# A change to a kernel

A Trainium2 kernel in raw Bass. Each change is traced through the code before it is run; then its result is given, and at the end why.

## The inputs

From the reference program:

~~~python
D_MODEL = 1024
BATCH = 1
SEQ = 256
DEPTH = 1
D_MIX = D_MODEL
EPS = 1e-6
NEG = -1e30
FORCE = 1e6
F_FLOOR = 1e-30
NSA_HEADS = 8
NSA_KV_GROUPS = 2
NSA_HD = 64
CMP_LEN = 32
CMP_STRIDE = 16
CMP_HID = 256
SEL_BLOCK = 64
SEL_TOPK = 16
SEL_QBLOCK = 32
WINDOW = 512
WIN_QBLOCK = 128
HG_HEADS = 4
HG_DK = 128
HG_DV = 128
HG_CHUNK = 64
D_FF = 2752
NSA_WIDTH = NSA_HEADS * NSA_HD
HG_WIDTH = HG_HEADS * HG_DV
KV_W = NSA_KV_GROUPS * NSA_HD
IN_SIZES = (NSA_WIDTH, KV_W, KV_W, KV_W, KV_W, KV_W, KV_W, NSA_HEADS * 3,
            HG_HEADS * HG_DK, HG_HEADS * HG_DK, HG_WIDTH, HG_WIDTH)
IN_COLS = sum(IN_SIZES)
IN_SPLITS = tuple(int(v) for v in np.cumsum(IN_SIZES)[:-1])
DEPTH_2 = 2
N_A = DEPTH_2 // 2
N_B = DEPTH_2 - N_A
PLE_DIM = 256
FOX_HEADS = 16
FOX_HEAD_DIM = D_MODEL // FOX_HEADS
FOX_IN = 3 * D_MODEL + FOX_HEADS
FOX_GATE_BIAS = 3.0
MLA_HEADS = 16
QK_NOPE_DIM = 128
QK_ROPE_DIM = 64
V_HEAD_DIM = 128
Q_LORA_RANK = 384
KV_LORA_RANK = 256
ROPE_THETA = 10000.0
def setup_inputs(seed=0):
    out = dict(first_inputs(seed))
    for name, value in second_inputs(seed + 1).items():
        if name != "x":
            out[name + "_2"] = value
    return out
def setup_inputs(seed=0):
    import zlib
    import numpy as np
    out = dict(_drawn_inputs(seed))
    spreads = {}
    factors = {'ffn1_norm': 5.764,
     'mix_norm': 4.595,
     'cmp_pos_k': 8.0,
     'cmp_pos_v': 22.148,
     'hgrn_out_norm': 7.341,
     'ffn2_norm': 8.0,
     'final_norm': 2.926,
     'ple_b_gate_2': 8.0,
     'fox_b_f_2': 44.448,
     'mla_q_norm_2': 8.0,
     'kv_norm_2': 8.0}
    for name, (base, spread) in spreads.items():
        noise = np.random.default_rng([zlib.crc32(name.encode()), seed]).standard_normal(out[name].shape)
        drawn = base * np.exp(spread * noise) if base else spread * noise
        out[name] = __import__('jax').numpy.asarray(drawn.astype(out[name].dtype))
    for name, factor in factors.items():
        out[name] = (out[name] * factor).astype(out[name].dtype)
    return out
~~~

## The kernel

This version passes the check below. Parts that the changes do not touch are left out, as marked.

~~~python
from contextlib import ExitStack
import numpy as np
import concourse.bass as bass
from concourse import mybir
F32 = mybir.dt.float32
F32R = mybir.dt.float32r
ALU = mybir.AluOpType
ACTF = mybir.ActivationFunctionType
AX_X = mybir.AxisListType.X
P = 128
SEQ = 256
TB = SEQ // P
D = 1024
KD = D // P
RMS_EPS = 1e-6
# ... lines 16 to 18 left out
FF_TILES = 22
GU = KD * 2 * P
FF_COLS = GU + D
# ... lines 22 to 31 left out
HG = 4
# ... lines 33 to 37 left out
FOX_H = 16
# ... lines 39 to 42 left out
CHUNK = 3072
# ... lines 44 to 83 left out
    def wait_ge(self, sem, value):
        if value > self.seen.get(id(sem), 0):
            self.engine.wait_ge(sem, value)
            self.seen[id(sem)] = value
# ... lines 88 to 99 left out
        self.pieces = list(zip(cuts, cuts[1:]))
# ... lines 101 to 103 left out
def weight_stream(t):
# ... lines 105 to 119 left out
    chunks, first = [], {}
# ... lines 121 to 124 left out
        first[name] = len(chunks)
# ... lines 126 to 135 left out
    hi = lo = pool = 0
# ... lines 137 to 143 left out
        c.pair = len(split) % 2
        c.before = split[-2] if len(split) >= 2 else None
# ... lines 146 to 156 left out
FFN = ("ffn_a", "ffn_b", "ffn_c", "ffn_d", "ffn_e", "ffn_f")
FFN_NORM = (1, 3, 4, 6, 8, 10)
N_TURNED = 11
def build(nc, t, out):
    with ExitStack() as ctx:
# ... lines 162 to 166 left out
        chunks, first = weight_stream(t)
        w_landed = [sem(f"w_landed_{i}") for i in range(RAW_SLOTS)]
        x_landed = [sem(f"x_landed_{b}") for b in range(TB)]
# ... lines 170 to 176 left out
        acc_made, added, squared, rooted, normed, turned, xT_hi_made, xT_lo_made, x_scaled = (
            sem(n) for n in ("acc_made", "added", "squared", "rooted", "normed", "turned", "xT_hi_made", "xT_lo_made",
                             "x_scaled"))
        minus_half_made, mean_made = sem("minus_half_made"), sem("mean_made")
        gate_up_made, silu_made, h_made, h_hi_made, h_lo_made, down_made = (
            sem(n) for n in ("gate_up_made", "silu_made", "h_made", "h_hi_made", "h_lo_made", "down_made"))
        act_own, dve_own = Own(act, sem("act_own")), Own(dve, sem("dve_own"))
        raw = [sb(f"w_raw{i}", [P, CHUNK]) for i in range(RAW_SLOTS)]
        w_hi = [sb(f"w_hi{i}", [P, CHUNK], F32R) for i in range(2)]
        w_lo = [sb(f"w_lo{i}", [P, CHUNK], F32R) for i in range(2)]
        x = sb("x", [P, TB, D])
        xn = sb("xn", [P, TB, D])
        xT_hi = sb("xT_hi", [P, KD, SEQ], F32R)
        xT_lo = sb("xT_lo", [P, KD, SEQ], F32R)
        gains = sb("gains", [P, 2 * D + CH])
        const = sb("const", [P, N_CONST])
        sig = [sb(f"ff_silu{i}", [P, SEQ]) for i in range(2)]
        hT_hi = [sb(f"hT_hi{i}", [P, SEQ], F32R) for i in range(2)]
        hT_lo = [sb(f"hT_lo{i}", [P, SEQ], F32R) for i in range(2)]
# ... lines 196 to 200 left out
        small = sb("small", [P, 64])
        psum = [ctx.enter_context(nc.psum_tensor(f"bank{i}", [P, 512], F32)) for i in range(8)]
# ... lines 203 to 212 left out
        def freed(i, upto):
            c = chunks[i]
            at = i - first[c.name]
# ... lines 216 to 223 left out
                "nsa_a": (mix_tile, 3), "nsa_b": (mix_tile, 6), "hg_fq": (mix_tile, 8 + 2 * at),
                "hg_g": (mix_tile, 16 + 2 * at), "nsa_v": (mix_tile, 20), "nsa_c": (mix_tile, 22),
                "hg_v": (mix_tile, 24 + 2 * at), "w_out1": (out_used, 1 + at), "w_out2": (acc_made, 8),
                "fox_f": (fox_tile, 1), "fox_v": (fox_tile, 3 + 2 * at), "fox_qk": (fox_tile, 11 + 2 * at),
# ... lines 228 to 233 left out
        def split_hi(i, piece):
# ... lines 235 to 239 left out
            nc.scalar.activation(w_hi[c.pair][:, a:b], raw[c.slot][:, a:b], ACTF.Copy).then_inc(w_hi_made, 1)
# ... lines 241 to 253 left out
        def wait_split(line, i, a=0, b=CHUNK):
            c = chunks[i]
            for j, (p, q) in enumerate(c.pieces):
                if p < b and q > a:
                    if j < c.by_pool:
                        line.wait_ge(w_lo_pool_made, c.pool_at[j])
                    else:
                        line.wait_ge(w_lo_made, c.lo_at[j])
        def feature_major(o, hi, lo, col, k_tiles, a_hi, a_lo, ks):
            last = 3 * k_tiles - 1
            n = 3 * ks[0]
            for k in ks:
                c = slice(col(k), col(k) + P)
                for w, a in ((hi, a_hi), (hi, a_lo), (lo, a_hi)):
                    ins = nc.tensor.matmul(o, w[:, c], a[:, k, :], start=(n == 0), stop=(n == last))
                    n += 1
            return ins
        def token_major(o, hi, lo, col, width, ks, a_hi, a_lo, b, first_k, last_k):
            n = 0
            for j, k in enumerate(ks):
                c = slice(col(j), col(j) + width)
                for a, w in ((a_hi, hi), (a_lo, hi), (a_hi, lo)):
                    ins = nc.tensor.matmul(o, a(k)[:, tok_of(b)], w[:, c], start=(first_k and n == 0),
                                           stop=(last_k and n == 3 * len(ks) - 1))
                    n += 1
# ... lines 279 to 331 stand in the diff
                wait_split(pe, i)
                ks = list(range(c * per, min(c * per + per, k_tiles)))
                for b in range(TB):
                    for half in range(2):
                        ins = token_major(psum[2 * b + half][:, :], w_hi[chunks[i].pair], w_lo[chunks[i].pair],
                                          lambda j: D * j + 512 * half, 512, ks, a_hi, a_lo, b, c == 0, i == todo[-1])
                        if i == todo[-1]:
                            ins.then_inc(signal or acc_made, 1)
                if i != todo[-1]:
                    ins.then_inc(out_used, 1)
        def pe_features(i, tiles, signal, a_hi=None, a_lo=None, k_tiles=KD, n=None, col=None):
            hi, lo = w_hi[chunks[i].pair], w_lo[chunks[i].pair]
            wait_split(pe, i)
            for j, (o, free) in enumerate(tiles):
                pe.wait_ge(*free)
                feature_major(o, hi, lo, col or (lambda k: (len(tiles) * k + j) * P), k_tiles, a_hi or xT_hi, a_lo or xT_lo,
                              range(k_tiles)).then_inc(signal, 1)
        def pe_tokens(i, width, tiles, signal):
            wait_split(pe, i)
            for b, (o, free) in enumerate(tiles):
                pe.wait_ge(*free)
                token_major(o, w_hi[chunks[i].pair], w_lo[chunks[i].pair], lambda k: width * k, width, range(KD),
# ... lines 354 to 366 stand in the diff
                ins.then_inc(squared, 1)
        def turned_views(n, p):
            b, k0 = p % 2, p // 2 * 4
            bank = psum[4 + 2 * b + p // 2]
            return [z[:, k0:k0 + 4, tok_of(b)] for z in (xT_hi, xT_lo)] + [bank[:, :].rearrange("p (k t) -> p k t", t=P)]
        def act_turn(n):
            for p in range(4):
                hi, _, got = turned_views(n, p)
                act.wait_ge(turned, 4 * n + p + 1)
                nc.scalar.activation(hi, got, ACTF.Copy).then_inc(xT_hi_made, 1)
        def act_scale(n):
            act.wait_ge(turned, 4 * n + 4)
            nc.scalar.activation(x[:, :, :], x[:, :, :], ACTF.Copy, scale=ALPHA).then_inc(x_scaled, 1)
        def act_ffn(f, behind):
            at, n0 = first[FFN[f]], FF_TILES * f
            def activate(i):
                s = i % 2
# ... lines 384 to 390 stand in the diff
                nc.scalar.activation(hT_hi[s][:, :], sig[s][:, :], ACTF.Copy).then_inc(h_hi_made, 1)
            split_hi(at, len(chunks[at].pieces) - 1)
            for i in range(FF_TILES):
                if i + 1 < FF_TILES:
                    split_hi(at + i + 1, 0)
                    split_hi(at + i + 1, 1)
                    activate(i)
                    split_hi(at + i + 1, 2)
                else:
                    for piece in range(behind):
                        split_hi(at + FF_TILES, piece)
                    activate(i)
        def act_split(i, a=0, b=None):
            for piece in range(a, len(chunks[i].pieces) if b is None else b):
                split_hi(i, piece)
        def dve_mean(n, b, eps):
            dve.wait_ge(squared, 2 * n + b + 1)
            m = dve_own.step(nc.vector.tensor_scalar(rstd[:, b:b + 1], square_sums[:, b, 0:1], 1.0 / D, eps, ALU.mult, ALU.add))
# ... lines 409 to 411 left out
        def dve_add(n, b, scale):
            for half in range(2):
                xs = x[:, b, half_of(half)]
                dve.wait_ge(acc_made, 4 * (n - 1) + 2 * b + half + 1)
                if n >= 4:
                    dve.wait_ge(x_scaled, n - 3)
                nc.vector.scalar_tensor_tensor(xs, psum[2 * b + half][:, :], scale, xs, ALU.mult, ALU.add,
                                               accum_out=row_sums[:, b, half:half + 1]).then_inc(added, 1)
        def dve_minus_mean(n, b):
            dve.wait_ge(added, 4 * (n - 1) + 2 * b + 2)
            m = dve_own.step(nc.vector.tensor_scalar(minus_mean[:, b:b + 1], row_sums[:, b, 0:1], -1.0 / D, None, ALU.mult))
            dve_own.wait(m)
            nc.vector.scalar_tensor_tensor(minus_mean[:, b:b + 1], row_sums[:, b, 1:2], -1.0 / D, minus_mean[:, b:b + 1],
                                           ALU.mult, ALU.add).then_inc(mean_made, 1)
# ... lines 426 to 430 left out
        def dve_ln_apply(n, b, c):
            xb = x[:, b, c]
            dve.wait_ge(gains_landed, 16 * (n + 1))
            dve.wait_ge(mean_made, 2 * (n - 4) + b + 1)
            dve.wait_ge(squared, 2 * n + b + 1)
            m = dve_own.step(nc.vector.scalar_tensor_tensor(xb, xb, minus_mean[:, b:b + 1], gains[:, c], ALU.add, ALU.mult))
            dve.wait_ge(rooted, 2 * n + b + 1)
            dve_own.wait(m)
            nc.vector.scalar_tensor_tensor(xb, xb, rstd[:, b:b + 1], gains[:, D + c.start:D + c.stop],
                                           ALU.mult, ALU.add).then_inc(normed, 1)
        def dve_turn(n, apply, eps):
            def low(p):
                hi, lo, got = turned_views(n, p)
                dve.wait_ge(xT_hi_made, 4 * n + p + 1)
                nc.vector.tensor_tensor(lo, got, hi.bitcast(F32), ALU.subtract).then_inc(xT_lo_made, 1)
            for p in range(4):
                b, k0 = p % 2, p // 2 * 4
                if p < 2:
                    dve_mean(n, b, eps)
                apply(n, b, slice(k0 * P, (k0 + 4) * P))
                if p >= 1:
                    low(p - 1)
            low(3)
        def dve_ffn(f, behind):
            at, n0 = first[FFN[f]], FF_TILES * f
            def activate(i):
                s = i % 2
                up = psum[3 if i == 0 else 4 + i % 4]
                dve.wait_ge(silu_made, n0 + i + 1)
                nc.vector.tensor_tensor(sig[s][:, :], sig[s][:, :], up[:, SEQ:2 * SEQ], ALU.mult).then_inc(h_made, 1)
                dve.wait_ge(h_hi_made, n0 + i + 1)
                nc.vector.tensor_tensor(hT_lo[s][:, :], sig[s][:, :], hT_hi[s][:, :].bitcast(F32),
                                        ALU.subtract).then_inc(h_lo_made, 1)
            split_lo(at, len(chunks[at].pieces) - 1)
            for i in range(FF_TILES):
                if i + 1 < FF_TILES:
                    split_lo(at + i + 1, 0)
                    split_lo(at + i + 1, 1)
                    activate(i)
                    split_lo(at + i + 1, 2)
                else:
                    for piece in range(behind):
                        split_lo(at + FF_TILES, piece)
                    activate(i)
        def dve_split(i, a=0, b=None):
            for piece in range(a, len(chunks[i].pieces) if b is None else b):
                split_lo(i, piece)
# ... lines 478 to 483 left out
        mix_tile, mix_copied, mix_mul = sem("mix_tile"), sem("mix_copied"), sem("mix_mul")
# ... lines 485 to 532 left out
        area = [raw[chunks[first["scratch"] + i].slot] for i in range(3)]
# ... lines 534 to 543 left out
        aT = [sig[0][:, i * P:(i + 1) * P] for i in range(2)]
        keT = [sig[1][:, i * P:(i + 1) * P] for i in range(2)]
        units = [(h, b) for h in range(HG) for b in range(TB)]
        STEPS = len(units)
        n_cmp = GROUPS * NB
        branches = [((s1[z], 0), (s0[z], 2), (sc[z], 4)) for z in range(2)]
        def states_done(u, half):
            return 15 * (u // 2) + (12 if u % 2 else 4) + (4 - u % 2 if half else 0)
        KEYS, SCORE1, SCORE0, VALUE, OUT_T, PAIRS, OUTPUT, WEIGHT1, WEIGHT0 = range(9)
        def bank_in(k, part):
            return psum[(0, 1, 2, 3, 4, 7)[(9 * k + part) % 6]]
# ... lines 555 to 569 stand in the diff
                bank = 4 + 2 * (h % 2)
                pe_features(first["hg_fq"] + h, [
                    (psum[bank][:, 0:SEQ], (mix_copied, (4, 6, 7, 9)[h])),
                    (psum[bank + 1][:, 0:SEQ], ((mix_copied, 5), none, (mix_mul, 1), (mix_mul, 2))[h])], mix_tile)
            pe_tokens(first["hg_g"], SEQ, [(psum[4][:, 0:SEQ], (mix_copied, 11)), (psum[5][:, 0:SEQ], (mix_mul, 3))], mix_tile)
            pe_tokens(first["hg_g"] + 1, SEQ, [(psum[6][:, 0:SEQ], (mix_copied, 13)), (psum[7][:, 0:SEQ], (mix_mul, 4))], mix_tile)
            pe_tokens(first["nsa_v"], VSW, [(psum[4][:, 0:VSW], (mix_mul, 5)), (psum[5][:, 0:VSW], (mix_mul, 6))], mix_tile)
            for kv in range(2):
                pe.wait_ge(mix_copied, kv + 1)
                for part in range(2):
                    c = chunks[first["cmp_w1"] + 2 * kv + part]
# ... lines 581 to 587 left out
            pe_features(first["nsa_c"], [(psum[6][:, 0:SEQ], (mix_mul, 7)), (psum[7][:, 0:SEQ], (mix_mul, 8))], mix_tile)
            pe_tokens(first["hg_v"], SEQ, [(psum[4][:, 0:SEQ], (mix_copied, 19)), (psum[5][:, 0:SEQ], (mix_copied, 20))], mix_tile)
# ... lines 590 to 709 left out
        def act_mixer():
            act_split(first["nsa_a"], 2)
            act_split(first["nsa_b"])
            for kv in range(2):
                act.wait_ge(mix_tile, kv + 1)
# ... lines 715 to 721 left out
            act.wait_ge(mix_tile, 3)
            nc.scalar.activation(keys[:, 0, :], psum[2][:, 0:SEQ], ACTF.Copy, scale=1.0).then_inc(mix_copied, 1)
            act.wait_ge(lb_diff_made, 1)
            nc.scalar.activation(lbt[:, HG:2 * HG], lbt[:, 0:HG], ACTF.Exp).then_inc(lb_exp_made, 1)
            act_split(first["hg_fq"])
            act.wait_ge(mix_tile, 4)
            nc.scalar.activation(keys[:, 1, :], psum[4][:, 0:SEQ], ACTF.Copy, scale=1.0).then_inc(mix_copied, 1)
            for j in range(2):
                act.wait_ge(mix_tile, 5 + j)
                nc.scalar.activation(q[:, j, :], psum[5 + j][:, 0:SEQ], ACTF.Copy, scale=HD ** -0.5).then_inc(mix_copied, 1)
            for h in range(HG):
                bank = 4 + 2 * (h % 2)
                act_split(first["hg_fq"] + h + 1)
                act.wait_ge(mix_tile, 7 + 2 * h)
                nc.scalar.activation(exp_b[:, h, :], psum[bank][:, 0:SEQ], ACTF.Sigmoid)
                nc.scalar.activation(hk[:, h, :], psum[bank][:, 0:SEQ], ACTF.Sigmoid, scale=-1.0).then_inc(mix_copied, 1)
                act.wait_ge(mix_tile, 8 + 2 * h)
                nc.scalar.activation(hq[:, h, :], psum[bank + 1][:, 0:SEQ], ACTF.Sigmoid).then_inc(mix_copied, 1)
            for half in range(2):
                act_split(first["hg_g"] + half + 1)
                for b in range(TB):
                    act.wait_ge(mix_tile, 15 + 2 * half + b)
                    nc.scalar.activation(hg[:, b, half * SEQ:(half + 1) * SEQ], psum[4 + 2 * half + b][:, 0:SEQ],
                                         ACTF.Sigmoid).then_inc(mix_copied, 1)
            for b in range(TB):
                act.wait_ge(mix_tile, 19 + b)
# ... lines 748 to 769 left out
            for j in (2, 3):
                act.wait_ge(mix_tile, 19 + j)
                nc.scalar.activation(q[:, j, :], psum[4 + j][:, 0:SEQ], ACTF.Copy, scale=HD ** -0.5).then_inc(mix_copied, 1)
            act_split(first["hg_v"] + 1)
            for half in range(2):
                for b in range(TB):
                    act.wait_ge(mix_tile, 23 + 2 * half + b)
# ... lines 777 to 799 left out
            def output_hi(u):
                h, b = units[u]
                act.wait_ge(hg_out_turned, u + 1)
                nc.scalar.activation(oT_hi[:, KD - HG + h, tok_of(b)], bank_in(u + 2, OUT_T)[:, 0:P], ACTF.Copy).then_inc(hg_hi_made, 1)
# ... lines 804 to 837 left out
        def dve_mixer():
# ... lines 839 to 863 left out
            for h in range(HG):
                bank = 4 + 2 * (h % 2)
                dve_split(first["hg_fq"] + h + 1)
                dve.wait_ge(mix_copied, 8 + 2 * h)
                nc.vector.tensor_tensor(hq[:, h, :], hq[:, h, :], psum[bank + 1][:, 0:SEQ], ALU.mult).then_inc(mix_mul, 1)
# ... lines 869 to 932 left out
            def gate_output(u):
# ... lines 934 to 936 left out
                nc.vector.tensor_scalar(rms[z][:, :], ssq[z][:, :], 1.0 / P, RMS_EPS, ALU.mult, ALU.add).then_inc(ms_made, 1)
# ... lines 938 to 1097 left out
        def dve_value_lo(lo, hi, o, a):
            dve.wait_ge(att_hi, a + 1)
            nc.vector.tensor_tensor(lo, o, hi.bitcast(F32), ALU.subtract).then_inc(att_lo, 1)
        fox_tile, fox_f_made, fox_v_made, fox_qk_made = (sem(n) for n in ("fox_tile", "fox_f_made", "fox_v_made", "fox_qk_made"))
        ones_made, log_made, cum_made, neg_made, cum_turned, q_cum_made, key_bias_made = (
            sem(n) for n in ("ones_made", "log_made", "cum_made", "neg_made", "cum_turned", "q_cum_made", "key_bias_made"))
        with ExitStack() as scope:
            def ft(name, shape, dt=F32):
                return sb("fox_" + name, shape, dt, scope)
            fox_hi, fox_lo = ft("oT_hi", [P, KD, SEQ], F32R), ft("oT_lo", [P, KD, SEQ], F32R)
            fox_q = [ft(f"q{i}", [P, SEQ]) for i in range(2)]
            fox_k = [ft(f"k{i}", [P, SEQ]) for i in range(2)]
            z_f, ones, cum, spare = (ft(n, [FOX_H, SEQ]) for n in ("f", "ones", "cum", "spare"))
            k_cum = ft("k_cum", [P, FOX_H * SEQ])
            q_cum = ft("q_cum", [P, TB, FOX_H])
            key_bias = [ft(f"bias{i}", [P, 3 * P]) for i in range(2)]
            fox_s = [ft(f"s{i}", [P, 3 * P]) for i in range(3)]
            fox_pT = [ft(f"pT{i}", [P, 3 * P]) for i in range(2)]
            fox_nm = [ft(f"nm{i}", [P, 2]) for i in range(3)]
            fox_sums = [ft(f"sums{i}", [P, 2]) for i in range(3)]
        N_PAIRS = FOX_H // 2
# ... lines 1119 to 1127 stand in the diff
            pe.wait_ge(cum_made, 1)
            for b in range(TB):
                ins = nc.tensor.transpose(psum[5][:, b * FOX_H:(b + 1) * FOX_H], cum[:, tok_of(b)], ident[0:FOX_H, 0:FOX_H])
            ins.then_inc(cum_turned, 1)
            pe_tokens(first["fox_v"] + 2, SEQ, tiles((fox_v_made, 3), (fox_v_made, 4)), fox_tile)
            pe_tokens(first["fox_v"] + 3, SEQ, tiles((fox_v_made, 5), (fox_v_made, 6)), fox_tile)
            def project(p, part):
# ... lines 1135 to 1140 left out
                feature_major(psum[6 + part][:, 0:SEQ], w_hi[chunks[i].pair], w_lo[chunks[i].pair], lambda k: (2 * k + part) * P,
                              KD, xT_hi, xT_lo, range(KD)).then_inc(fox_tile, 1)
# ... lines 1143 to 1151 left out
            for h in range(FOX_H + 3):
                if h < FOX_H:
# ... lines 1154 to 1156 left out
                if 2 <= h < FOX_H + 2:
                    pe_turn_weights(fox_s[(h - 2) % 3], h - 2)
                if h >= 3:
                    if h == 3:
                        pe.wait_ge(q_cum_made, 1)
                    pe_values(psum[4 + (h - 3) % 2][fox_rows(h - 3), 0:SEQ], lambda b: xn[:, b, (h - 3) * 64:(h - 2) * 64],
                              fox_pT[(h - 3) % 2], h - 3)
            pe.wait_ge(att_lo, FOX_H)
            pe_out(("fox_o1", "fox_o2"), lambda k: fox_hi[:, k, :], lambda k: fox_lo[:, k, :], KD, 3)
        def act_fox():
            def copy_values(i):
                for b in range(TB):
                    act.wait_ge(fox_tile, 2 + 2 * i + b)
                    nc.scalar.activation(xn[:, b, i * SEQ:(i + 1) * SEQ], psum[7 - b][:, 0:SEQ], ACTF.Copy).then_inc(fox_v_made, 1)
# ... lines 1171 to 1177 stand in the diff
            act_own.wait(act_own.step(nc.scalar.activation(spare[:, :], z_f[:, :], ACTF.Abs)))
            act_own.wait(act_own.step(nc.scalar.activation(spare[:, :], spare[:, :], ACTF.Exp, scale=-1.0)))
            nc.scalar.activation(spare[:, :], spare[:, :], ACTF.Ln, bias=1.0).then_inc(log_made, 1)
            act_split(first["fox_v"] + 2)
            copy_values(1)
            act_split(first["fox_v"] + 3)
            copy_values(2)
            act_split(first["fox_qk"])
            copy_values(3)
            act_split(first["fox_qk"] + 1)
            def copy_projected(p, part):
                dst, scale = ((fox_q, 64 ** -0.5), (fox_k, 1.0))[part]
                act.wait_ge(fox_tile, 10 + 2 * p + part)
# ... lines 1191 to 1195 left out
            for h in range(FOX_H + 3):
                if h < FOX_H:
                    act_softmax(fox_s[h % 3], fox_nm[h % 3], fox_sums[h % 3], 1.0, h)
                nxt = h // 2 + 1
                if nxt < N_PAIRS:
                    act_split(first["fox_qk"] + nxt + 1, h % 2 * 2, h % 2 * 2 + 2)
# ... lines 1202 to 1210 left out
        def dve_fox():
# ... lines 1212 to 1214 left out
            dve_own.wait(dve_own.step(nc.vector.scalar_tensor_tensor(z_f[:, :], z_f[:, :], 0.0, spare[:, :], ALU.min, ALU.subtract)))
            dve.wait_ge(ones_made, 1)
            nc.vector.tensor_tensor_scan(cum[:, :], ones[:, :], z_f[:, :], 0.0, ALU.mult, ALU.add).then_inc(cum_made, 1)
# ... lines 1218 to 1221 left out
            nc.vector.tensor_copy(q_cum[:, :, :].rearrange("p b h -> p (b h)"), psum[5][:, 0:TB * FOX_H]).then_inc(q_cum_made, 1)
# ... lines 1223 to 1284 left out
        def lat_views(j):
            b = j % 2
            n, hi, lo = ((kk, ckv_hi, ckv_lo), (kq, cq_hi, cq_lo))[j // 2]
            bank = psum[(6 if j < 2 else 4) + b]
            return n, hi[:, :, tok_of(b)], lo[:, :, tok_of(b)], bank[:, 0:n * P].rearrange("p (k t) -> p k t", t=P), bank
        def mla_out(h):
            hi, lo = (xT_hi, xT_lo) if h < KD else (o2_hi, o2_lo)
            return hi[:, h % KD, :], lo[:, h % KD, :]
        def pe_shared_kv():
            pe.wait_ge(added, 4 * 7 + 4)
            none = (mla_tile, 0)
            pe_tokens(first["kv_down1"], KL, [(psum[b][:, 0:KL], none) for b in range(TB)], mla_tile)
            pe_features(first["kv_down2"], [(psum[2 + j][:, 0:SEQ], none) for j in range(2)], mla_tile)
        def pe_mla():
            wait_xT(8, range(KD))
            none = (mla_tile, 0)
            pe_tokens(first["mla_dq"], QL, [(psum[4 + b][:, 0:QL], none) for b in range(TB)], mla_tile)
            for j in range(2 * TB):
                n, _, _, _, bank = lat_views(j)
# ... lines 1304 to 1329 left out
            def scores(h):
                j, z = h % 2, h // 2 % 2
                rows = slice(64 * j, 64 * j + 64)
                bank = psum[h % 2]
# ... lines 1334 to 1362 left out
        def act_latents(js):
            for j in js:
                src, dst, _, tile = latents[j]
                act.wait_ge(mla_tile, tile)
                nc.scalar.activation(dst, src, ACTF.Square, accum_out=lat_stat[:, j, 0:1]).then_inc(lat_squared, 1)
        def act_mla():
# ... lines 1369 to 1371 left out
            for j in range(2 * TB):
                _, hi, _, got, _ = lat_views(j)
                act.wait_ge(lat_turned, j + 1)
                nc.scalar.activation(hi, got, ACTF.Copy).then_inc(lat_hi, 1)
            act_split(first["mla_up"] + 1)
            def copied(dst, bank, width, tile, free):
                act.wait_ge(mla_tile, tile)
                act.wait_ge(*free)
                nc.scalar.activation(dst, psum[bank][:, 0:width], ACTF.Copy).then_inc(mla_copied, 1)
# ... lines 1381 to 1413 left out
        def dve_latents(js):
            for j in js:
                src, dst, gain, _ = latents[j]
# ... lines 1417 to 1419 left out
                nc.vector.tensor_scalar(rs, lat_stat[:, j, 0:1], 1.0 / width, RMS_EPS, ALU.mult, ALU.add).then_inc(lat_mean, 1)
                dve.wait_ge(lat_rooted, j + 1)
                dve.wait_ge(kvq_landed, 32)
                nc.vector.scalar_tensor_tensor(dst, src, rs, gain, ALU.mult, ALU.mult).then_inc(lat_made, 1)
        def dve_mla():
# ... lines 1425 to 1428 left out
            nc.vector.tensor_tensor(sig[0][:, :], psum[3][:, 0:SEQ], cst("sin"), ALU.mult).then_inc(k_rope_made, 1)
            dve.wait_ge(k_rope_made, 2)
            nc.vector.tensor_tensor(k_rope[:, :], k_rope[:, :], sig[0][:, :], ALU.add).then_inc(k_rope_made, 1)
            dve_split(first["mla_up"])
            dve_latents((2, 3))
            for j in range(2 * TB):
                _, hi, lo, got, _ = lat_views(j)
                dve.wait_ge(lat_hi, j + 1)
                nc.vector.tensor_tensor(lo, got, hi.bitcast(F32), ALU.subtract).then_inc(lat_lo, 1)
# ... lines 1438 to 1453 left out
            for h in range(MLA_H + 3):
# ... lines 1455 to 1465 left out
                if h >= 3:
                    hi, lo = mla_out(h - 3)
# ... lines 1468 to 1486 left out
        def pe_ple_project(layer):
            e = ple[layer]
            pe.wait_ge(added, 4 * (9 if layer else 5) + 4)
            pe.wait_ge(pT_lo_made, layer + 1)
            pe_out((f"ple{layer}_p",), lambda k: e["hi"][:, k, :], lambda k: e["lo"][:, k, :], 2, 2, proj_made)
        def pe_ple_gate(layer):
            wait_xT(10 if layer else 6, range(KD))
            pe.wait_ge(proj_kept, 4 * layer + 4)
            pe_out((f"ple{layer}_g1", f"ple{layer}_g2"), lambda k: xT_hi[:, k, :], lambda k: xT_lo[:, k, :], KD, 3)
        def act_ple_project(layer):
            e = ple[layer]
            act.wait_ge(ple_landed, 32 * (layer + 1))
            nc.scalar.activation(e["hi"][:, :, :], e["pT"][:, :, :], ACTF.Copy).then_inc(pT_hi_made, 1)
# ... lines 1500 to 1514 left out
        def dve_ple_project(layer):
            e = ple[layer]
            dve.wait_ge(pT_hi_made, layer + 1)
            nc.vector.tensor_tensor(e["lo"][:, :, :], e["pT"][:, :, :], e["hi"][:, :, :].bitcast(F32), ALU.subtract).then_inc(pT_lo_made, 1)
# ... lines 1519 to 1522 left out
        def dve_ple_add(layer, n, b):
            e = ple[layer]
            for half in range(2):
                c = half_of(half)
                dve.wait_ge(acc_made, 4 * (n - 1) + 2 * b + half + 1)
                dve.wait_ge(ple_landed, 32 * (layer + 1))
                nc.vector.tensor_tensor(e["z"][:, b, c], psum[2 * b + half][:, :], e["bias"][:, c], ALU.add).then_inc(biased_made, 1)
            for half in range(2):
# ... lines 1531 to 1536 left out
                nc.vector.scalar_tensor_tensor(x[:, b, c], e["z"][:, b, c], 1.0, x[:, b, c], ALU.mult, ALU.add,
                                               accum_out=row_sums[:, b, half:half + 1]).then_inc(added, 1)
        def sp_program():
            def load(i):
# ... lines 1541 to 1544 left out
                if left >= 0:
                    name = chunks[left].name
                    at = left - first[name]
                    if name == "cmp_w1":
                        sp.wait_ge(hid_tile, at + 1)
                    elif name == "scratch" and at == 2:
                        sp.wait_ge(hg_out_made, STEPS)
                    elif name == "scratch":
                        sp.wait_ge(pair_made, STEPS - 1 + at)
                        sp.wait_ge(valued, HEADS - 1 + at)
# ... lines 1555 to 1563 left out
            for b in range(TB):
                nc.sync.dma_start(x[:, b, :], t["x"][tok_of(b), :]).then_inc(x_landed[b], 16)
# ... lines 1566 to 1569 left out
            nc.sync.dma_start(small[:, 0:HG + 2], t["small"]).then_inc(small_landed, 16)
# ... lines 1571 to 1587 left out
            nc.sync.dma_start(k_cum[:, :], t["cum_scratch"].rearrange("h s -> (h s)").unsqueeze(0).to_broadcast(
                [P, FOX_H * SEQ])).then_inc(cum_in_landed, 16)
# ... lines 1590 to 1592 left out
            nc.sync.dma_start(ple[0]["bias"][:, :], t["gains"][14:15, 0:D].to_broadcast([P, D])).then_inc(ple_landed, 16)
# ... lines 1594 to 1602 left out
            load_gains(10)
            nc.sync.dma_start(ple[1]["pT"][:, :, :], t["pT"][1, :, :, :]).then_inc(ple_landed, 16)
            nc.sync.dma_start(ple[1]["bias"][:, :], t["gains"][15:16, 0:D].to_broadcast([P, D])).then_inc(ple_landed, 16)
            loads(first["ffn_f"] + RAW_SLOTS, len(chunks))
            load_gains(11)
            sp.wait_ge(normed, 46)
            nc.sync.dma_start(out.rearrange("(b p) d -> p b d", p=P), x[:, :, :]).then_inc(out_landed, 16)
# ... lines 1610 to 1637 stand in the diff
        def act_program():
            act_squares(0, x, False)
            act_turn(0)
            act_split(first["ffn_a"], 0, 4)
            act_ffn(0, 2)
            act_squares(1, x, False)
            act_turn(1)
            act_mixer()
            act_squares(2, x, False)
            act_turn(2)
            act_ffn(1, 2)
            act_squares(3, x, False)
            act_turn(3)
            act_scale(3)
            act_ffn(2, 2)
            act_squares(4, x, True)
            act_turn(4)
# ... lines 1655 to 1657 left out
            act_turn(5)
# ... lines 1659 to 1663 left out
            act_turn(6)
# ... lines 1665 to 1675 left out
            act_split(first["mla_dq"])
            act.wait_ge(mla_tile, 4)
            act_turn(8)
# ... lines 1679 to 1681 left out
            act_turn(9)
# ... lines 1683 to 1687 left out
            act_turn(10)
# ... lines 1689 to 1692 left out
                act_ple_sigmoid(1, b)
                act_squares(11, x, True, (b,))
        def dve_program():
            to_xn = lambda n, b, c: dve_rms_apply(n, b, c, xn)
            in_place = lambda n, b, c: dve_rms_apply(n, b, c, x)
            def add_blocks(n, scale):
                for b in range(TB):
                    dve_add(n, b, scale)
                    if n >= 4:
                        dve_minus_mean(n, b)
            dve_turn(0, to_xn, RMS_EPS)
            dve_split(first["ffn_a"], 0, 4)
            dve_ffn(0, 2)
            add_blocks(1, 0.5)
            dve_turn(1, to_xn, RMS_EPS)
            dve_mixer()
            add_blocks(2, 1.0)
            dve_turn(2, to_xn, RMS_EPS)
            dve_ffn(1, 2)
            add_blocks(3, 0.5)
            dve_turn(3, in_place, RMS_EPS)
            dve_ffn(2, 2)
            add_blocks(4, 0.5)
            dve_turn(4, dve_ln_apply, LN_EPS)
            dve_fox()
            add_blocks(5, 1.0)
            dve_turn(5, dve_ln_apply, LN_EPS)
# ... lines 1720 to 1722 left out
            dve_turn(6, dve_ln_apply, LN_EPS)
# ... lines 1724 to 1727 left out
            dve_turn(7, dve_ln_apply, LN_EPS)
# ... lines 1729 to 1774 left out
def ffn_chunks(w_gu, w_down):
# ... lines 1776 to 1778 left out
    gate = rows_of(wide(w_gu[:, :f])).reshape(P, KD, FF_TILES, 1, P)
    up = rows_of(wide(w_gu[:, f:])).reshape(P, KD, FF_TILES, 1, P)
    gu = np.concatenate([gate, up], 3).transpose(2, 0, 1, 3, 4).reshape(FF_TILES, P, GU)
    down = np.concatenate([w_down, np.zeros((pad, D), np.float32)], 0).reshape(FF_TILES, P, D)
# ... lines 1783 to 1789 left out
def layouts(a):
# ... lines 1791 to 1801 left out
    nq, kc, vc, ks, vs, kw, vw, gl, hq, hf, hi, hg = (w[:, e - s:e] for e, s in zip(ends, sizes))
# ... lines 1803 to 1817 left out
    small = np.zeros((P, HG + 2), np.float32)
# ... lines 1819 to 1843 left out
    down = a["kv_w_down_2"]
    half = ROPE // 2
# ... lines 1846 to 1873 left out
~~~

## The check

Each version is built for the chip and then run in the instruction-level simulator with its race detector on. The run must end, and the outputs must be finite and agree with the reference within bounds. A version can fail by a data race, a semaphore race, a deadlock, NaN or inf, wrong values, a read of memory that it has not written, or a refusal by the build. The simulator fills memory that was never written with NaN and refuses most reads of bytes that still belong to an earlier tile.

## Change 1, to the kernel above

~~~diff
--- before.py
+++ after.py
@@ -279,53 +279,76 @@
             return ins
         def wait_xT(n, ks):
             pe.wait_ge(xT_lo_made, 4 * n + (2 if ks[-1] < 4 else 4))
-        def pe_turn(n, src):
-            for p in range(4):
+        def pe_turn(n, src, pieces=range(4)):
+            for p in pieces:
                 b, k0 = p % 2, p // 2 * 4
                 bank = psum[4 + 2 * b + p // 2]
                 pe.wait_ge(normed, 4 * n + p + 1)
                 for i in range(4):
                     ins = nc.tensor.transpose(bank[:, i * P:(i + 1) * P], src[:, b, (k0 + i) * P:(k0 + i + 1) * P], ident)
                 ins.then_inc(turned, 1)
-        def pe_ffn(f, n):
+        def pe_first(n, src, i, tiles):
+            hi, lo = w_hi[chunks[i].pair], w_lo[chunks[i].pair]
+            front, back = range(KD // 2), range(KD // 2, KD)
+            def of_high(ks):
+                wait_split(pe, i, 0, len(tiles) * P * (ks[-1] + 1))
+                for j, o in enumerate(tiles):
+                    for k in ks:
+                        c = slice((len(tiles) * k + j) * P, (len(tiles) * k + j + 1) * P)
+                        nc.tensor.matmul(o, hi[:, c], xT_hi[:, k, :], start=(k == 0), stop=False)
+                        nc.tensor.matmul(o, lo[:, c], xT_hi[:, k, :], start=False, stop=False)
+            def of_low(ks, signal=None):
+                for j, o in enumerate(tiles):
+                    for k in ks:
+                        c = slice((len(tiles) * k + j) * P, (len(tiles) * k + j + 1) * P)
+                        ins = nc.tensor.matmul(o, hi[:, c], xT_lo[:, k, :], start=False, stop=(k == KD - 1))
+                    if signal is not None:
+                        ins.then_inc(signal, 1)
+                return ins
+            def products(signal=None):
+                pe_turn(n, src, (0, 1, 2))
+                pe.wait_ge(xT_hi_made, 4 * n + 2)
+                of_high(front)
+                pe_turn(n, src, (3,))
+                pe.wait_ge(xT_lo_made, 4 * n + 2)
+                of_low(front)
+                pe.wait_ge(xT_hi_made, 4 * n + 4)
+                of_high(back)
+                pe.wait_ge(xT_lo_made, 4 * n + 4)
+                return of_low(back, signal)
+            return products
+        def pe_ffn(f, n, src):
             at = first[FFN[f]]
             def gate_up(i):
                 c = at + i
                 hi, lo = w_hi[chunks[c].pair], w_lo[chunks[c].pair]
                 bank = psum[4 + i % 4]
+                if i == 0:
+                    pe_first(n, src, c, (psum[2][:, 0:SEQ], psum[3][:, SEQ:2 * SEQ]))().then_inc(gate_up_made, 1)
+                    return
                 wait_split(pe, c, 0, GU)
-                if i == 0:
-                    for ks in (range(KD // 2), range(KD // 2, KD)):
-                        wait_xT(n, ks)
-                        feature_major(bank[:, 0:SEQ], hi, lo, lambda k: 2 * P * k, KD, xT_hi, xT_lo, ks)
-                        ins = feature_major(psum[3][:, SEQ:2 * SEQ], hi, lo, lambda k: 2 * P * k + P, KD, xT_hi, xT_lo, ks)
-                    ins.then_inc(gate_up_made, 1)
-                    return
                 if i >= 4:
                     pe.wait_ge(h_made, FF_TILES * f + i - 3)
                 feature_major(bank[:, 0:SEQ], hi, lo, lambda k: 2 * P * k, KD, xT_hi, xT_lo, range(KD))
                 feature_major(bank[:, SEQ:2 * SEQ], hi, lo, lambda k: 2 * P * k + P, KD, xT_hi, xT_lo,
                               range(KD)).then_inc(gate_up_made, 1)
-            def down(tiles):
-                for b in range(TB):
-                    for half in range(2):
-                        for i in tiles:
-                            c = at + i
-                            wait_split(pe, c, GU, FF_COLS)
-                            pe.wait_ge(h_lo_made, FF_TILES * f + i + 1)
-                            s = i % 2
-                            ins = token_major(psum[2 * b + half][:, :], w_hi[chunks[c].pair], w_lo[chunks[c].pair],
-                                              lambda j: GU + 512 * half, 512, (0,), lambda k: hT_hi[s], lambda k: hT_lo[s],
-                                              b, i == 0, i == FF_TILES - 1)
-                        if len(tiles) == 2:
-                            ins.then_inc(acc_made, 1)
-                if len(tiles) == 1:
-                    ins.then_inc(down_made, 1)
+            def down(i, b):
+                c, s = at + i, i % 2
+                wait_split(pe, c, GU, FF_COLS)
+                pe.wait_ge(h_lo_made, FF_TILES * f + i + 1)
+                return [token_major(psum[2 * b + half][:, :], w_hi[chunks[c].pair], w_lo[chunks[c].pair],
+                                    lambda j: GU + 512 * half, 512, (0,), lambda k: hT_hi[s], lambda k: hT_lo[s],
+                                    b, i == 0, i == FF_TILES - 1) for half in range(2)]
             for i in range(FF_TILES):
                 gate_up(i)
                 if 1 <= i < FF_TILES - 1:
-                    down((i - 1,))
-            down((FF_TILES - 2, FF_TILES - 1))
+                    down(i - 1, 0)
+                    down(i - 1, 1)[1].then_inc(down_made, 1)
+            down(FF_TILES - 2, 1)
+            down(FF_TILES - 2, 0)
+            for b in range(TB):
+                for ins in down(FF_TILES - 1, b):
+                    ins.then_inc(acc_made, 1)
         def pe_out(names, a_hi, a_lo, k_tiles, per, signal=None):
             todo = [first[name] + i for name in names for i in range(t[name].shape[0])]
             for c, i in enumerate(todo):
@@ -354,13 +377,13 @@
                             lambda k: xT_hi[:, k, :], lambda k: xT_lo[:, k, :], b, True, True).then_inc(signal, 1)
         def act_squares(n, src, mean, blocks=range(TB)):
             for b in blocks:
-                if n == 0:
-                    act.wait_ge(x_landed[b], 16)
-                elif mean:
-                    act.wait_ge(mean_made, 2 * (n - 4) + b + 1)
-                else:
-                    act.wait_ge(added, 4 * (n - 1) + 2 * b + 2)
                 for half in range(2):
+                    if n == 0:
+                        act.wait_ge(x_landed[b], 16)
+                    elif mean:
+                        act.wait_ge(mean_made, 2 * (n - 4) + b + 1)
+                    else:
+                        act.wait_ge(added, 4 * (n - 1) + 2 * b + half + 1)
                     ins = nc.scalar.activation(xn[:, b, half_of(half)], src[:, b, half_of(half)], ACTF.Square,
                                                bias=minus_mean[:, b:b + 1] if mean else 0.0,
                                                accum_out=square_sums[:, b, half:half + 1])
@@ -384,7 +407,8 @@
                 act.wait_ge(gate_up_made, n0 + i + 1)
                 if i >= 2:
                     act.wait_ge(h_lo_made, n0 + i - 1)
-                nc.scalar.activation(sig[s][:, :], psum[4 + i % 4][:, 0:SEQ], ACTF.Silu).then_inc(silu_made, 1)
+                gate = psum[2 if i == 0 else 4 + i % 4]
+                nc.scalar.activation(sig[s][:, :], gate[:, 0:SEQ], ACTF.Silu).then_inc(silu_made, 1)
                 act.wait_ge(h_made, n0 + i + 1)
                 if i >= 2:
                     act.wait_ge(*freed(at + i - 2, FF_COLS))
@@ -555,15 +579,7 @@
         def nsa_rows(h):
             return h % 4, slice(64 * (h // 4), 64 * (h // 4) + HD), slice(64 * (h % 2), 64 * (h % 2) + HD)
         def pe_mixer():
-            i = first["nsa_a"]
-            hi, lo = w_hi[chunks[i].pair], w_lo[chunks[i].pair]
-            for ks in (range(KD // 2), range(KD // 2, KD)):
-                wait_xT(1, ks)
-                wait_split(pe, i, 0, 3 * P * (ks[-1] + 1))
-                for j in range(3):
-                    ins = feature_major(psum[j][:, 0:SEQ], hi, lo, lambda k: (3 * k + j) * P, KD, xT_hi, xT_lo, ks)
-                    if ks[0]:
-                        ins.then_inc(mix_tile, 1)
+            pe_first(1, xn, first["nsa_a"], [psum[j][:, 0:SEQ] for j in range(3)])(mix_tile)
             none = (mix_copied, 0)
             pe_features(first["nsa_b"], [(psum[4 + j][:, 0:SEQ], none) for j in range(3)], mix_tile)
             for h in range(HG):
@@ -1119,9 +1135,8 @@
         def fox_rows(h):
             return slice(64 * (h % 2), 64 * (h % 2) + 64)
         def pe_fox():
-            wait_xT(4, range(KD))
             none = (fox_tile, 0)
-            pe_features(first["fox_f"], [(psum[6][:, 0:SEQ], none)], fox_tile)
+            pe_first(4, x, first["fox_f"], [psum[0][:, 0:SEQ]])(fox_tile)
             tiles = lambda f0, f1: [(psum[7][:, 0:SEQ], f0), (psum[6][:, 0:SEQ], f1)]
             pe_tokens(first["fox_v"], SEQ, tiles(none, (fox_f_made, 1)), fox_tile)
             pe_tokens(first["fox_v"] + 1, SEQ, tiles((fox_v_made, 1), (fox_v_made, 2)), fox_tile)
@@ -1171,7 +1186,7 @@
             act_split(first["fox_v"])
             act.wait_ge(fox_tile, 1)
             act.wait_ge(small_landed, 16)
-            nc.scalar.activation(z_f[:, :], psum[6][0:FOX_H, 0:SEQ], ACTF.Identity, bias=small[0:FOX_H, HG + 1:HG + 2]).then_inc(fox_f_made, 1)
+            nc.scalar.activation(z_f[:, :], psum[0][0:FOX_H, 0:SEQ], ACTF.Identity, bias=small[0:FOX_H, HG + 1:HG + 2]).then_inc(fox_f_made, 1)
             act_split(first["fox_v"] + 1)
             copy_values(0)
             act.wait_ge(fox_f_made, 1)
@@ -1610,28 +1625,20 @@
             sp.wait_ge(out_landed, 16)
         def pe_program():
             pe.wait_ge(ident_landed, 16)
-            pe_turn(0, xn)
-            pe_ffn(0, 0)
-            pe_turn(1, xn)
+            pe_ffn(0, 0, xn)
             pe_mixer()
-            pe_turn(2, xn)
-            pe_ffn(1, 2)
-            pe_turn(3, x)
-            pe_ffn(2, 3)
-            pe_turn(4, x)
+            pe_ffn(1, 2, xn)
+            pe_ffn(2, 3, x)
             pe_fox()
-            pe_turn(5, x)
-            pe_ffn(3, 5)
+            pe_ffn(3, 5, x)
             pe_ple_project(0)
             pe_turn(6, x)
             pe_ple_gate(0)
-            pe_turn(7, x)
-            pe_ffn(4, 7)
+            pe_ffn(4, 7, x)
             pe_shared_kv()
             pe_turn(8, x)
             pe_mla()
-            pe_turn(9, x)
-            pe_ffn(5, 9)
+            pe_ffn(5, 9, x)
             pe_ple_project(1)
             pe_turn(10, x)
             pe_ple_gate(1)
~~~

### Trace

1. The hunks, in order.
- `pe_turn` gains `pieces`. It touches banks 4, 6, 5, 7 and semaphores `normed` and `turned`.
- `pe_first` is new. It interleaves three transposes, the front products, the fourth transpose, then the rest. It touches `w_hi`, `w_lo`, `xT_hi`, `xT_lo`, `xT_hi_made` and `xT_lo_made`.
- `pe_ffn`: tile 0's gate moves from bank 4 to bank 2, and up stays in bank 3. `down` is re-cut per block, and the tail order changes.
- `act_squares`: the wait becomes one per half on `added`.
- `act_ffn`: tile 0's gate is read from bank 2.
- `pe_mixer`: `nsa_a` goes through `pe_first`, banks 0 to 2.
- `pe_fox`, `act_fox`: `fox_f` moves from bank 6 to bank 0.
- `pe_program`: `pe_turn` calls before FFNs, mixer and fox move inside `pe_first`.

2. Is bank 2 free when tile 0's gate starts there? `pe_turn(n, src, (0, 1, 2))` waits `normed` up to 4n+3. Piece p=1 is block 1, whose apply follows `squared` 2n+2. That needs `added` 4(n-1)+4, or `mean_made`, which itself waits for that `added`. `dve_add` reads banks 2 and 3 before those increments. For n=0 no reader precedes. The next writer, `down(0, 1)`, waits `h_lo_made` 22f+1, behind `silu_made` (bank 2 read) and `h_made` (bank 3 read). Closed.

3. Accumulation. In `of_high`, `start=(k == 0)` holds only for the first matmul of each tile, and each tile has its own bank. The transposes go to banks 4 to 7, so they clear no bits of banks 0 to 3. Each k gets hi·hi, lo·hi and hi·lo, three products as before. `stop` falls at k=7 of `of_low`. The sum is the same in another order.

4. Increments. For `nsa_a`, `of_low(back, mix_tile)` increments once per tile, three in all, matching `nsa_b`'s count from 4. For fox it is once. For the FFN `signal` is None and the returned last matmul increments `gate_up_made` once; PE matmuls complete in program order, so it also covers the gate tile.

5. The order of waits inside `products`, first call (f=0, n=0, chunk `ffn_a` 0). PE runs:
- transposes p=0, 1, 2, giving `turned` = 3;
- `pe.wait_ge(xT_hi_made, 2)`;
- `of_high(front)`, whose first line is `wait_split(pe, i, 0, 2 * P * 4)`, columns 0 to 1024;
- only then `pe_turn(n, src, (3,))`, giving `turned` = 4.
In the old version all four transposes preceded `wait_split`. Who makes the split pieces of this chunk, and when?

6. ACT's program prints, without a gap: `act_squares(0, x, False)`, `act_turn(0)`, `act_split(first["ffn_a"], 0, 4)`, `act_ffn(0, 2)`. `act_turn(0)` at p=3 executes `act.wait_ge(turned, 4)`. With `turned` at 3, ACT stops there. Its `split_hi` of piece 0 is behind that wait on a strict FIFO queue, and the semaphore wait blocks what follows.

7. DVE's program prints `dve_turn(0, to_xn, RMS_EPS)`, then `dve_split(first["ffn_a"], 0, 4)`. `dve_turn` ends in `low(3)`, which executes `dve.wait_ge(xT_hi_made, 4)`. That fourth increment comes from ACT's p=3 activation. DVE stops there too, before any `split_lo` of this chunk.

8. Does `wait_split` need any of this? Piece 0 starts at column 0, so `p < b and q > a` is true for it whatever the cuts are. The wait is on `w_lo_made` or, for `j < c.by_pool`, on `w_lo_pool_made`. Could the Pool engine satisfy it alone? The lines of the Pool split are left out. The only printed writer of `w_hi` is the ACT activation `nc.scalar.activation(w_hi[c.pair][:, a:b], ...).then_inc(w_hi_made, 1)`, and a low part is the residue after the high part, so it needs that write. `ffn_a` 0 is the first chunk, so its values cannot have been met by an earlier chunk's increments without a stale read.

9. The cycle is therefore: PE waits for the split of `ffn_a` piece 0. The split waits for ACT to pass `turned` >= 4. `turned` 4 is issued by PE after `wait_split`. No load timing changes it.

10. Do other calls share it? `nsa_a`: `act_ffn(0, 2)` and `dve_ffn(0, 2)` split pieces 0 and 1 of the next chunk before the turn, and `act_mixer` begins at piece 2. The front needs columns below 1536; the cuts are left out. `ffn_c` and `fox_f` are likewise split ahead by `behind` = 2. Only `ffn_a` has nothing ahead of its turn.

11. Remaining places. `down(20, 1)` then `down(20, 0)` keep per-bank order, since start was at i=0. Tail: `down(21, b)` increments `acc_made` on each half, four in all, in order b0h0, b0h1, b1h0, b1h1, as `dve_add` expects.

12. `act_squares` per half: with n=1, b=0, half 0 waits `added` 1, half 1 waits `added` 2. Each reads only its own half of `x`, which that `dve_add` half wrote. The `xn` half it overwrites was last read by PE transposes before the previous sublayer's products. Closed.

13. Fox bank 0: `dve_add(4)` reads it before `normed` of n=4, and ACT reads it after `fox_tile` 1. The next bank 0 use is in left-out lines, after projections gated by later splits. `fox_v` into bank 6 still waits `fox_f_made` 1, and bank 6's transpose has been read by `xT_lo_made` 20. Closed as far as printed.

14. Weighing. Data, banks and counts hold on the printed lines. The first `pe_first` puts a wait for `ffn_a`'s split ahead of the fourth transpose, while ACT and DVE split `ffn_a` only after consuming that transpose. The cycle stands on every schedule and is met at the start of the kernel. The forecast is a deadlock; the residual doubt is the unseen Pool split code.

Verdict before the run: it deadlocks (chance of passing: 5 in 100).

### Result

The version deadlocked.

~~~text
DeadlockException: Deadlock detected!
simulate(): machine quiescent with 32 timeline(s) still parked — deadlock:
  core 0 I-13244: parked on SemWait { wait: SyncWait { sync_type: semaphore, id: 126, ant_name: Some("turned"), wait_mode: sem_ge_imm, wait_value: Some(4), wait_reg: None }, receive_overhead_ns: 8 }
  core 0 I-15680: parked on SemWait { wait: SyncWait { sync_type: semaphore, id: 127, ant_name: Some("xT_hi_made"), wait_mode: sem_ge_imm, wait_value: Some(4), wait_reg: None }, receive_overhead_ns: 7 }
[cut]
~~~

## Trying a fix

Step 9 found this cycle. The uncut lines fit ACT's wait `turned` >= 4 and DVE's wait `xT_hi_made` >= 4, both for n=0. The repair must split `ffn_a` before `act_turn(0)` and `dve_turn(0, ...)`, keeping `pe_first`'s interleaving.

~~~diff
--- before.py
+++ after.py
@@ -1645,6 +1645,6 @@
         def act_program():
             act_squares(0, x, False)
+            act_split(first["ffn_a"], 0, 4)
             act_turn(0)
-            act_split(first["ffn_a"], 0, 4)
             act_ffn(0, 2)
             act_squares(1, x, False)
@@ -1708,6 +1708,6 @@
                     if n >= 4:
                         dve_minus_mean(n, b)
+            dve_split(first["ffn_a"], 0, 4)
             dve_turn(0, to_xn, RMS_EPS)
-            dve_split(first["ffn_a"], 0, 4)
             dve_ffn(0, 2)
             add_blocks(1, 0.5)
~~~

ACT and DVE now reach pieces 0 to 3 without needing the fourth transpose, so PE can pass `wait_split` and issue it. The pieces keep their order on each engine, so their counts stand. The last piece follows the turns as before. The risk is in left-out lines: the Pool's order, or a later FFN whose pieces are split only after its turn, which would show the same cycle at a higher count. Passing is likely. Chance of passing: 77 in 100.

The patched version passed the check.

The run confirms that splitting `ffn_a` before both turns ends the deadlock; the patched version was not run on a chip. This cures the fault. "must split `ffn_a` before" both turns is too strong: ACT needs the front's pieces before p=3, and DVE needs whichever of their low parts it makes before `low(3)`. How those low parts are shared between DVE and Pool stands in left-out lines, so it is not shown that the DVE swap was needed. That the FFNs other than `ffn_a` and `ffn_c` are split ahead of their turns rested on left-out lines too; neither swap was tested alone.

## Why change 1 failed

The rule follows from each engine's program order and its semaphore waits: whatever a wait needs may not stand behind something that the waiting engine issues only later. Before the change, `pe_turn(0, xn)` issued all four transposes ahead of any `wait_split`.

A chip should hang too (not run): the Trainium skill on hangs names an unsatisfiable set of semaphore waits as a usual cause.

The trace in hindsight. The forecast before the run was right, and by the real cause; steps 5 to 7 decided it. The recount agrees: 2 × 128 × 4 = 1024 columns for the FFN, 3 × 128 × 4 = 1536 for `nsa_a`. One side reason is false: step 12 says that the `xn` half was last read by PE transposes before the previous sublayer's products. The fourth transpose now comes after the front products, and for n=5 `xn` was last used as the fox values, which `pe_values` reads. The order there rests on `added` and `mean_made`, which follow `acc_made` of the sublayer before, so the step's conclusion stands. Step 8 leaned on left-out Pool split lines, and step 10 on left-out cuts. The deadlock settles that Pool alone did not free PE. The patched version's pass, with the other `pe_first` calls unchanged, settles step 10's doubt for the simulator.

To carry over. When a consumer's work is moved between the parts of a handshake with other engines, list every wait that the moved work brings and check that its producers are not queued behind the part now postponed. Check the first call separately, where nothing was prepared ahead by an earlier stage.
